# A change to a kernel

A Trainium2 kernel in Tile for eight cores. Each change is traced through the code before it is run; then its result is given, and at the end why.

## The inputs

From the reference program:

~~~python
D_MODEL = 1024
BATCH = 1
SEQ = 1024
DEPTH = 1
D_MIX = 2 * D_MODEL
D_SSD = D_MIX // 2
SSD_HEAD_DIM = 64
SSD_HEADS = D_SSD // SSD_HEAD_DIM
SSD_GROUPS = 4
SSD_STATE = 128
SSD_CONV = 4
SSD_CHUNK = 128
D_POOL = D_MIX - D_SSD
POOL_WINDOWS = (2, 4, 8, 16)
POOL_GROUPS = len(POOL_WINDOWS)
POOL_GROUP_DIM = D_POOL // POOL_GROUPS
D_XBC = D_SSD + 2 * SSD_GROUPS * SSD_STATE
D_IN_PROJ = D_SSD + D_XBC + SSD_HEADS + D_POOL
D_FF = 2816
N_MOD = 9
FFN_RES = 0.5
EPS = 1e-6
kernel_name = "hybrid_ssd_pool_macaron_adaln"
~~~

The reference program's inputs, by name, type and shape, before any split over the cores:

~~~text
x: bfloat16 [1, 1024, 1024]
c: bfloat16 [1, 1024]
w_ada: bfloat16 [1, 1024, 9216]
b_ada: bfloat16 [1, 9216]
ffn1_norm: bfloat16 [1, 1024]
ffn1_w_gate: bfloat16 [1, 1024, 2816]
ffn1_w_up: bfloat16 [1, 1024, 2816]
ffn1_w_down: bfloat16 [1, 2816, 1024]
mix_norm: bfloat16 [1, 1024]
w_in: bfloat16 [1, 1024, 4112]
conv_w: bfloat16 [1, 4, 2048]
conv_b: bfloat16 [1, 2048]
dt_bias: bfloat16 [1, 16]
a_log: bfloat16 [1, 16]
d_skip: bfloat16 [1, 16]
ssd_norm_w: bfloat16 [1, 1024]
pool_w: bfloat16 [1, 4, 256, 256]
pool_b: bfloat16 [1, 4, 256]
pool_scale: bfloat16 [1, 1024]
w_out: bfloat16 [1, 2048, 1024]
ffn2_norm: bfloat16 [1, 1024]
ffn2_w_gate: bfloat16 [1, 1024, 2816]
ffn2_w_up: bfloat16 [1, 1024, 2816]
ffn2_w_down: bfloat16 [1, 2816, 1024]
final_norm: bfloat16 [1024]
~~~

## The kernel

This version passes the check below. Parts that the changes do not touch are left out, as marked.

~~~python
import numpy as np
import concourse.bass as bass
from concourse import mybir
from concourse.libnrt import PhysicalAddress, get_dma_mask_from_physical, logical_to_physical_core_id
BF = mybir.dt.bfloat16
F32 = mybir.dt.float32
ACT = mybir.ActivationFunctionType
ALU = mybir.AluOpType
AX = mybir.AxisListType
POOL = mybir.EngineType.Pool
NODE = 128
GROUP = [list(range(8))]
ALL8 = ("core_a", "core_b", "hbm")
NW = 16
HALO = 16
NT = 128 * 2 + HALO
NO = 128 + HALO
EPS = 1e-6
KORDER = (0, 2, 1, 3, 4, 6, 5, 7)
INFLIGHT = 4
TA = 64
def input_shard_spec():
    return {
        "w_ada": (None, ALL8, None),
        "c": (None, ALL8),
        "ffn1_w_gate": (None, None, "hbm"),
        "ffn1_w_up": (None, None, "hbm"),
        "ffn1_w_down": (None, "hbm", None),
        "ffn2_w_gate": (None, None, "hbm"),
        "ffn2_w_up": (None, None, "hbm"),
        "ffn2_w_down": (None, "hbm", None),
    }
def phys_of(arm, r):
    lg = arm.logical - arm.logical % 8 + r
    return logical_to_physical_core_id(lg, arm.node_id_4 & 1, trn_type="TRN2")
def pair_send(tc, cc, sem, dst_of, src_of):
    for arm in tc.SwitchCoreId([POOL], n=2 * NODE):
        me = arm.logical % 8
        pd = phys_of(arm, me ^ 1)
        pa = PhysicalAddress.from_phys(pd)
        mask = get_dma_mask_from_physical(arm.pa.phys, pd)
        cc.remote_dma(dst_of(me), src_of(me), remote_sem=sem, pid=pa.pnc, routing_id=pa.rid, dma_engine_mask=mask)
def send_to_root(tc, cc, sem, dst_of, src, acquire):
    for arm in tc.SwitchCoreId([POOL], n=2 * NODE):
        me = arm.logical % 8
        pd = phys_of(arm, 0)
        pa = PhysicalAddress.from_phys(pd)
        if me:
            cc.remote_dma(dst_of(me), src, remote_sem=sem, pid=pa.pnc, routing_id=pa.rid, dma_engine_mask=get_dma_mask_from_physical(arm.pa.phys, pd))
        else:
            n = sum(bin(get_dma_mask_from_physical(phys_of(arm, r), pd)).count("1") for r in range(1, 8))
            cc.wait_inc(sem, n, acquire=acquire)
def kernel(tc, ins, outs):
    nc = tc.nc
    PE, DVE, SC, GP, SP = nc.tensor, nc.vector, nc.scalar, nc.gpsimd, nc.sync
# ... lines 56 to 63 left out
    with ExitStack() as es:
        cpool = es.enter_context(tc.sbuf_pool(name="const", bufs=1))
        wpool = es.enter_context(tc.sbuf_pool(name="wts", bufs=NW))
        work = es.enter_context(tc.sbuf_pool(name="work", bufs=1))
        rot = es.enter_context(tc.sbuf_pool(name="rot", bufs=3))
        psum = es.enter_context(tc.psum_pool(name="psum", bufs=6))
        paux = es.enter_context(tc.psum_pool(name="paux", bufs=2))
        def mm_tile(dt=F32):
            return psum.tile([128, 512 if dt == F32 else 1024], dt, name="mm", tag="mm")
        def aux_tile(dt=F32):
            return paux.tile([128, 512 if dt == F32 else 1024], dt, name="aux", tag="aux")
        rx1 = [work.tile([128, 2, NO], BF, name=f"rx1_{i}") for i in range(4)]
        st_rx = work.tile([128, 8, 132], BF, name="st_rx")
        prev = work.tile([128, 8, 128], BF, name="prev")
        h3p = [work.tile([128, 4, 128], BF, name=f"h3p{i}") for i in range(2)]
        rx2 = [work.tile([128, 8, TA], BF, name=f"rx2_{i}") for i in range(2)]
        fin = [work.tile([128, 8, 512], BF, name=f"fin_{i}") for i in range(2)]
        modA = work.tile([128, 8, 16], F32, name="modA")
        modB = work.tile([128, 8, 24], F32, name="modB")
        modC = work.tile([128, 8, 32], F32, name="modC")
# ... lines 84 to 87 left out
        ones_bf = cpool.tile([128, 128], BF, name="ones_bf")
        GP.memset(ones_bf[:], 1.0)
        wones = cpool.tile([128, 512], BF, name="wones")
        GP.memset(wones[:], 1.0)
        ident = cpool.tile([128, 128], BF, name="ident")
        GP.affine_select(out=ident[:], in_=ones_bf[:], pattern=[[1, 128]], compare_op=ALU.is_equal, fill=0.0, base=0, channel_multiplier=-1)
        epst = cpool.tile([128, 1], F32, name="epst")
        DVE.memset(epst[:], EPS)
        onet = cpool.tile([128, 1], F32, name="onet")
        DVE.memset(onet[:], 1.0)
        wadaA = wpool.tile([128, 2048], BF, name="wadaA", tag="w")
# ... lines 99 to 101 left out
        cvec = cpool.tile([128, 1], BF, name="cvec")
        SC.dma_start(out=cvec[:], in_=ins["c"].rearrange("o p -> p o"))
        SC.preload_act_table_set("natural_log_exp_and_others")
        xA = work.tile([128, 1024], BF, name="xA", tag="F")
        xB = work.tile([128, 1024], BF, name="xB", tag="G")
        xH = work.tile([HALO, 1024], BF, name="xH")
        pbase = (pid // 2) * 256
        hbase = ((pid // 2 + 3) % 4) * 256 + 240
        SP.dma_start(out=xH[:], in_=x2d[bass.ds(hbase, HALO), :])
        SP.dma_start(out=xA[:], in_=x2d[bass.ds(pbase, 128), :])
        SP.dma_start(out=xB[:], in_=x2d[bass.ds(pbase + 128, 128), :])
        v0 = cpool.tile([72, 128], BF, name="v0")
        SC.dma_start(out=v0[:], in_=ins["b_ada"][0].rearrange("(t p) -> t p", p=128))
        v1 = cpool.tile([112, 128], BF, name="v1")
        SC.dma_start(out=v1[0:8, :], in_=ins["ffn1_norm"][0].rearrange("(t p) -> t p", p=128))
        issued = []
        def load(out, in_):
            ins_ = SP.dma_start(out=out, in_=in_).ins
            if len(issued) >= INFLIGHT:
                tc.add_manual_dep(ins_, issued[-INFLIGHT].name, mybir.DependencyInfo(mybir.DependencyClass.Sync, mybir.DependencyReason.DATA), reason="few loads under way")
            issued.append(ins_)
        def load_cols(src, c0, n):
            w = wpool.tile([128, 8, 256], BF, name="wc", tag="w")
            v = src.rearrange("(k p) f -> p k f", p=128)
            if n < 64:
                load(w[:, :, 0:n], v[:, :, c0:c0 + n])
            else:
                for h in range(2):
                    load(w[:, 4 * h:4 * h + 4, 0:n], v[:, 4 * h:4 * h + 4, c0:c0 + n])
            return w
        def load_rows(src, k0, n):
            w = wpool.tile([128, 2, 1024], BF, name="wr", tag="w")
            v = src.rearrange("(k p) f -> p k f", p=128)
            for h in range(n):
                load(w[:, h, :], v[:, k0 + h, :])
            return w
        def keep_warm(n):
            ps = aux_tile()
            for _ in range(n):
                PE.matmul(ps[:], lhsT=ones_bf[:], rhs=wones[:], start=True, stop=True)
        csil = cpool.tile([128, 1], BF, name="csil")
        ctmp = cpool.tile([128, 1], F32, name="ctmp")
        SC.activation(ctmp[:], cvec[:], ACT.Exp, scale=-1.0)
        rcol = cpool.tile([128, 4], F32, name="rcol")
        DVE.memset(rcol[:], 1.0)
        DVE.tensor_scalar_add(ctmp[:], ctmp[:], 1.0)
        DVE.reciprocal(ctmp[:], ctmp[:])
        DVE.tensor_mul(csil[:], cvec[:], ctmp[:])
        modp = cpool.tile([128, 72], F32, name="modp")
        keep_warm(7)
        psm = aux_tile()
        for t in range(16):
            PE.matmul(psm[:, t:t + 1], lhsT=wadaA[:, t * 128:(t + 1) * 128], rhs=csil[:], start=True, stop=True)
        DVE.tensor_copy(modp[:, 0:16], psm[:, 0:16])
        inc = cc.remote_dma_broadcast_einops(modA[:], modp[:, 0:16], remote_sem=sems[0], repeat="R p f -> S p R f")
        cc.wait_inc(sems[0], inc, acquire=[modA[:]])
        xsq = work.tile([128, 1024], BF, name="xsq", tag="sq")
        xsq3 = work.tile([HALO, 1024], BF, name="xsq3", tag="L")
        xsq2 = work.tile([128, 1024], BF, name="xsq2", tag="K")
        SC.activation(xsq[:], xA[:], ACT.Square, accum_out=rcol[:, 0:1])
        DVE.scalar_tensor_tensor(xsq3[:], xH[:], 1.0, xH[:], ALU.mult, ALU.mult, accum_out=rcol[0:HALO, 1:2])
        SC.activation(xsq2[:, 512:1024], xB[:, 512:1024], ACT.Square, accum_out=rcol[:, 3:4])
        DVE.scalar_tensor_tensor(xsq2[:, 0:512], xB[:, 0:512], 1.0, xB[:, 0:512], ALU.mult, ALU.mult, accum_out=rcol[:, 2:3])
        DVE.tensor_add(rcol[:, 2:3], rcol[:, 2:3], rcol[:, 3:4])
        SC.activation(rcol[:, 0:3], rcol[:, 0:3], ACT.Ln, bias=epst[:], scale=1.0 / 1024)
        SC.activation(rcol[:, 0:3], rcol[:, 0:3], ACT.Exp, scale=-0.5)
        DVE.tensor_scalar_mul(xA[:], xA[:], rcol[:, 0:1])
        SC.activation(xB[:, 512:1024], xB[:, 512:1024], ACT.Copy, scale=rcol[:, 2:3])
        DVE.tensor_scalar_mul(xH[:], xH[:], rcol[0:HALO, 1:2])
        DVE.tensor_scalar_mul(xB[:, 0:512], xB[:, 0:512], rcol[:, 2:3])
        vecs = cpool.tile([128, 208], F32, name="vecs")
        psv = aux_tile(BF)
        PE.transpose(psv[:, 0:72], v0[:], ident[0:72, 0:72])
        PE.transpose(psv[:, 72:80], v1[0:8, :], ident[0:8, 0:8])
        DVE.tensor_copy(vecs[:, 0:80], psv[:, 0:80])
        bada = vecs[:, 0:72]
        n1w, mixw, n2w, finw = (vecs[:, 72 + 8 * i:80 + 8 * i] for i in range(4))
        cw = lambda k, t: vecs[:, 104 + 16 * k + t:105 + 16 * k + t]
        cb_ = lambda t: vecs[:, 168 + t:169 + t]
        ssdw = lambda t: vecs[:, 184 + t:185 + t]
        plb = lambda t: vecs[:, 192 + t:193 + t]
        pls = lambda t: vecs[:, 200 + t:201 + t]
        mod = cpool.tile([128, 72], F32, name="mod")
        sc1 = cpool.tile([128, 8], F32, name="sc1")
        DVE.tensor_reduce(out=mod[:, 0:16], in_=modA[:].rearrange("p r f -> p f r"), axis=AX.X, op=ALU.add)
        DVE.tensor_add(mod[:, 0:16], mod[:, 0:16], bada[:, 0:16])
        DVE.scalar_tensor_tensor(sc1[:], mod[:, 8:16], 1.0, n1w, ALU.add, ALU.mult)
        h1 = work.tile([128, 8, NT], BF, name="h1", tag="C")
        keep_warm(12)
        px = [mm_tile(BF) for _ in range(4)]
        pxo = lambda d, a, b: px[d // 2][:, (d % 2) * NT + a:(d % 2) * NT + b]
        for d in range(8):
            cs = slice(d * 128, (d + 1) * 128)
            PE.transpose(pxo(d, 0, HALO), xH[:, cs], ident[0:HALO, 0:HALO])
            PE.transpose(pxo(d, HALO, HALO + 128), xA[:, cs], ident[:])
        for d in KORDER:
            PE.transpose(pxo(d, HALO + 128, NT), xB[:, d * 128:(d + 1) * 128], ident[:])
        for d in KORDER:
            if d // 2 % 2:
                DVE.tensor_scalar(h1[:, d, :], pxo(d, 0, NT), sc1[:, d:d + 1], mod[:, d:d + 1], ALU.mult, ALU.add)
            else:
                SC.activation(h1[:, d, :], pxo(d, 0, NT), ACT.Identity, bias=mod[:, d:d + 1], scale=sc1[:, d:d + 1])
        triu = cpool.tile([128, 128], BF, name="triu")
        GP.affine_select(out=triu[:], in_=ones_bf[:], pattern=[[1, 128]], compare_op=ALU.is_ge, fill=0.0, base=0, channel_multiplier=-1)
        negm = cpool.tile([128, 4, 128], BF, name="negm")
        GP.memset(negm[:], 0.0)
        GP.affine_select(out=negm[:], in_=negm[:], pattern=[[0, 4], [1, 128]], compare_op=ALU.is_ge, fill=-1e30, base=0, channel_multiplier=-1)
        om = cpool.tile([128, 128], BF, name="om")
        GP.memset(om[:], 1.0 / 1024)
        og = cpool.tile([128, 128], BF, name="og")
        GP.memset(og[:], 1.0 / 256)
        sel = cpool.tile([96, 16, 128], BF, name="sel")
        GP.memset(sel[:], 0.0)
        for b in range(3):
            GP.affine_select(out=sel[:], in_=sel[:], pattern=[[1, 16], [0, 128]], compare_op=ALU.not_equal, fill=1.0, base=32 * b, channel_multiplier=-1)
        ah = cpool.tile([128, 2, 32], BF, name="ah")
# ... lines 218 to 220 left out
        hg1 = cpool.tile([128, 8], F32, name="hg1")
        hg3 = cpool.tile([128, 8], F32, name="hg3")
        sc2 = cpool.tile([128, 8], F32, name="sc2")
        sc3 = cpool.tile([128, 8], F32, name="sc3")
        g2 = mod[:, 40:48]
        v2 = cpool.tile([24, 128], BF, name="v2")
        rows = cpool.tile([128, 3, 16], BF, name="rows")
        pc = cpool.tile([128, 513], F32, name="pc")
        dg = cpool.tile([128, 8, 128], BF, name="dg")
        an = cpool.tile([128, 16], F32, name="an")
        xT = work.tile([128, 8, NO], BF, name="xT", tag="A")
        plbs = cpool.tile([128, 8], F32, name="plbs")
        late = {}
        def load_ada(part, c0, n):
            late[part] = []
            for c in range(c0, c0 + n, 16):
                m = min(16, c0 + n - c)
                w = wpool.tile([128, 2048], BF, name="wadaB", tag="w")
                late[part].append((w, c, m))
                for b in range(0, m, 8):
                    load(w[:, b * 128:b * 128 + 1024], ins["w_ada"][0][:, (c + b) * 128:(c + b) * 128 + 1024])
        def late_loads():
            load_ada(0, 16, 24)
            late["xO"] = xO = work.tile([128, 1024], BF, name="xO", tag="F")
            late["xOH"] = xOH = work.tile([HALO, 1024], BF, name="xOH", tag="xH2")
# ... lines 246 to 282 left out
        def late_vectors():
            DVE.tensor_reduce(out=mod[:, 16:40], in_=modB[:].rearrange("p r f -> p f r"), axis=AX.X, op=ALU.add)
            DVE.tensor_add(mod[:, 16:40], mod[:, 16:40], bada[:, 16:40])
            DVE.tensor_scalar_mul(hg1[:], mod[:, 16:24], 0.5)
            DVE.scalar_tensor_tensor(sc2[:], mod[:, 32:40], 1.0, mixw, ALU.add, ALU.mult)
        def last_vectors():
            DVE.tensor_reduce(out=mod[:, 40:72], in_=modC[:].rearrange("p r f -> p f r"), axis=AX.X, op=ALU.add)
            DVE.tensor_add(mod[:, 40:72], mod[:, 40:72], bada[:, 40:72])
            DVE.tensor_scalar_mul(hg3[:], mod[:, 64:72], 0.5)
            DVE.scalar_tensor_tensor(sc3[:], mod[:, 56:64], 1.0, n2w, ALU.add, ALU.mult)
        def diagonals():
            DVE.tensor_mul(plbs[:], vecs[:, 192:200], vecs[:, 200:208])
            dcol = cpool.tile([128, 8], F32, name="dcol")
            dv = rows[:, 2, :].rearrange("p (t two) -> p t two", two=2)
            DVE.tensor_copy(dcol[0:64, :], dv[0:64, :, 0])
            DVE.tensor_copy(dcol[64:128, :], dv[64:128, :, 1])
            for t in range(8):
                DVE.tensor_scalar_mul(dg[:, t, :], ident[:], dcol[:, t:t + 1])
        def gate(act, f, cols, pg, pu):
            n = cols.stop - cols.start
            sg = rot.tile([128, NT], BF, name="sg", tag="sg")
            SC.activation(sg[:, 0:n], pg[:, cols], ACT.Silu)
            DVE.tensor_mul(act[:, f, cols], pu[:, cols], sg[:, 0:n])
        wg, wu, wd = ins["ffn1_w_gate"][0], ins["ffn1_w_up"][0], ins["ffn1_w_down"][0]
        act1 = work.tile([128, 11, NT], BF, name="act1", tag="act")
        cw_ = [(load_cols(wg, 0, 256), load_cols(wu, 0, 256))]
        first = [mm_tile() for _ in range(2)]
        for i, k in enumerate(KORDER):
            for c, p in zip(cw_[0], first):
                PE.matmul(p[:, 0:NT], lhsT=c[:, k, 0:128], rhs=h1[:, k, :], start=(i == 0), stop=(i == 7))
        first += [mm_tile() for _ in range(2)]
        for c, p in zip(cw_[0], first[2:]):
            for k in range(8):
                PE.matmul(p[:, 0:NT], lhsT=c[:, k, 128:256], rhs=h1[:, k, :], start=(k == 0), stop=(k == 7))
        for f in range(2):
            gate(act1, f, slice(0, NT), *first[2 * f:2 * f + 2])
        for f in range(2, 11):
            if f % 2 == 0:
                ncol = 256 if f < 10 else 128
                cg, cu = load_cols(wg, f * 128, ncol), load_cols(wu, f * 128, ncol)
            cols = slice((f % 2) * 128, (f % 2) * 128 + 128)
# ... lines 324 to 332 left out
        tx1 = [work.tile([128, 2, NO], BF, name=f"tx1_{i}") for i in range(4)]
        def down1(i, off, tail=None):
            po = mm_tile()
            for j in range(2):
                d = 2 * i + j
                for k in range(11):
                    PE.matmul(po[:, j * NO:(j + 1) * NO], lhsT=wr[k // 2][:, k % 2, d * 128:(d + 1) * 128], rhs=act1[:, k, bass.ds(off, NO)], start=(k == 0), stop=(k == 10 and tail is None))
                if tail:
                    tail(po[:, j * NO:(j + 1) * NO], j)
            return po
# ... lines 343 to 352 left out
        xo = work.tile([128, 8, NO], F32, name="xo", tag="B")
        sq2 = work.tile([128, 8, NO], BF, name="sq2", tag="sq")
        pss = aux_tile()
        for i in range(4):
            cc.wait_inc(sems[2 + i], 16, acquire=[rx1[i][:]])
        for i in range(4):
            po = down1(i, par * 128, tail=lambda o, j: PE.matmul(o, lhsT=ident[:], rhs=rx1[i][:, j, :], start=False, stop=True))
            for j in range(2):
                d = 2 * i + j
                DVE.scalar_tensor_tensor(xo[:, d, :], po[:, j * NO:(j + 1) * NO], hg1[:, d:d + 1], xT[:, d, :], ALU.mult, ALU.add)
                SC.activation(sq2[:, d, :], xo[:, d, :], ACT.Square)
            for d in (range(2 * i - 2, 2 * i) if i < 3 else range(4, 8)):
                if d >= 0:
                    PE.matmul(pss[:, 0:NO], lhsT=om[:], rhs=sq2[:, d, :], start=(d == 0), stop=(d == 7))
        late_products(1)
        keep_warm(5)
        def rstd(rst, ps):
            SC.activation(rst, ps, ACT.Ln, bias=epst[:])
            SC.activation(rst, rst, ACT.Exp, scale=-0.5)
        def norm_apply(x, n, rst, sc, sh, out_of):
            for d in range(8):
                if d % 2 == 0:
                    t = rot.tile([128, NO], F32, name="xn", tag="xn")
                    DVE.scalar_tensor_tensor(t[:, 0:n], x[:, d, :], sc[:, d:d + 1], rst, ALU.mult, ALU.mult)
                    SC.activation(out_of(d), t[:, 0:n], ACT.Identity, bias=sh[:, d:d + 1])
                else:
                    t = rot.tile([128, NO], F32, name="xp", tag="xp")
# ... lines 380 to 384 left out
        rst2 = work.tile([128, NO], F32, name="rst2", tag="rst")
        rstd(rst2[:], pss[:, 0:NO])
        h2 = work.tile([128, 8, NO], BF, name="h2", tag="H")
# ... lines 388 to 398 left out
        dtv = cpool.tile([128, 16], F32, name="dtv")
        t16 = cpool.tile([128, 16], F32, name="t16")
        dt = cpool.tile([128, 16], F32, name="dt")
        adt = cpool.tile([128, 16], F32, name="adt")
        rr = cpool.tile([96, 128], BF, name="rr")
        nrr = cpool.tile([96, 128], BF, name="nrr")
        rd = cpool.tile([96, 128], F32, name="rd")
        rm = cpool.tile([96, 128], BF, name="rm")
        acs = cpool.tile([128, 32], F32, name="acs")
        dsv = cpool.tile([128, 16], F32, name="dsv")
        zs = work.tile([128, 8, 128], BF, name="zs", tag="G")
        st = work.tile([128, 8, 132], BF, name="st", tag="F")
        def decay_1():
            SC.activation(an[:], rows[:, 1, :], ACT.Exp)
            DVE.tensor_add(dtv[:], pdt[:, 0:16], rows[:, 0, :])
            DVE.scalar_tensor_tensor(t16[:], dtv[:], -1.0, dtv[:], ALU.mult, ALU.min)
            SC.activation(t16[:], t16[:], ACT.Exp)
            SC.activation(t16[:], t16[:], ACT.Ln, bias=onet[:])
        def decay_2():
            DVE.scalar_tensor_tensor(dt[:], dtv[:], 0.0, t16[:], ALU.max, ALU.add)
            DVE.scalar_tensor_tensor(adt[:], dt[:], -1.0, an[:], ALU.mult, ALU.mult)
            DVE.tensor_copy(ah[:, 0, 0:16], adt[:])
            DVE.tensor_sub(ah[:, 1, 0:16], adt[:], ah[:, 0, 0:16])
        def decay_3():
            prw = aux_tile()
            for b in range(3):
                for j in range(2):
                    PE.matmul(prw[32 * b:32 * b + 32, 0:128], lhsT=ah[:, j, :], rhs=triu[:], start=(j == 0), stop=(j == 1))
            DVE.tensor_copy(rr[:], prw[0:96, 0:128])
            DVE.tensor_sub(rd[:], prw[0:96, 0:128], rr[:])
            DVE.tensor_copy(rr[32:64, :], rd[32:64, :])
            DVE.tensor_copy(rm[64:96, :], rd[64:96, :])
            DVE.tensor_sub(rr[64:96, :], rd[64:96, :], rm[64:96, :])
            DVE.tensor_scalar_mul(nrr[:], rr[:], -1.0)
        def decay_4():
            pcs = aux_tile()
            PE.matmul(pcs[:, 0:16], lhsT=rr[:], rhs=sel[:, :, 0], start=True, stop=True)
            PE.matmul(pcs[:, 16:32], lhsT=rr[:, 127:128].broadcast_to([96, 128]), rhs=sel[:, :, 0], start=True, stop=True)
            DVE.tensor_copy(acs[:], pcs[:, 0:32])
            DVE.tensor_sub(dsv[:], acs[:, 16:32], acs[:, 0:16])
            SC.activation(dsv[:], dsv[:], ACT.Exp)
            DVE.tensor_mul(dsv[:], dsv[:], dt[:])
            ae = acs[:, 16:32].rearrange("p (a b) -> p a b", b=2)
            GP.tensor_copy(st[:, :, 128:130], ae)
            GP.tensor_sub(st[:, :, 130:132], ae, st[:, :, 128:130])
        xbc = work.tile([128, 16, 128], BF, name="xbc", tag="C")
        cvs = {}
        def project(t):
            if t % 2 == 0:
                cvs["w"] = load_cols(w_in, 1024 + t * 128, 256)
            ps = mm_tile()
            for k in range(8):
                PE.matmul(ps[:, 0:131], lhsT=cvs["w"][:, k, (t % 2) * 128:(t % 2) * 128 + 128], rhs=h2[:, k, 13:NO], start=(k == 0), stop=(k == 7))
            cvs[t] = ps
        def conv(*ts):
            os = []
            for t in ts:
                if t % 4 == 0:
                    cvs["cv"] = rot.tile([128, 4, 128], F32, name="cv", tag="cv")
                os.append(cvs["cv"][:, t % 4, :])
                SC.activation(os[-1], cvs[t][:, 0:128], ACT.Identity, bias=cb_(t), scale=cw(0, t))
            for k in range(1, 4):
                for t, o in zip(ts, os):
                    DVE.scalar_tensor_tensor(o, cvs[t][:, k:128 + k], cw(k, t), o, ALU.mult, ALU.add)
        def silu(t):
            SC.activation(xbc[:, t:t + 4, :], cvs["cv"][:], ACT.Silu)
        btok = work.tile([128, 4, 128], BF, name="btok", tag="I")
        xdt = work.tile([128, 16, 64], BF, name="xdt", tag="K")
        xds = work.tile([128, 16, 64], BF, name="xds", tag="L")
        ptk = {}
        def token_major(half):
            px = mm_tile(BF)
            for t in range(4):
                PE.transpose(px[:, t * 128:(t + 1) * 128], xbc[:, 4 * half + t, :], ident[:])
            hs = slice(8 * half, 8 * half + 8)
            ptk[half] = px[:, 0:512].rearrange("p (h c) -> p h c", c=64)
            DVE.tensor_mul(xds[:, hs, :], ptk[half], dsv[:, hs].unsqueeze(2).broadcast_to([128, 8, 64]))
        def x_dt(half):
            hs = slice(8 * half, 8 * half + 8)
            DVE.tensor_mul(xdt[:, hs, :], ptk[half], dt[:, hs].unsqueeze(2).broadcast_to([128, 8, 64]))
        def states(half):
            pst = mm_tile()
            for g in (2 * half, 2 * half + 1):
                o = pst[:, (g % 2) * 256:(g % 2) * 256 + 256]
                PE.matmul(o, lhsT=btok[:, g, :], rhs=xds[:, 4 * g:4 * g + 4, :], start=True, stop=True)
            SC.copy(st[:, 4 * half:4 * half + 4, 0:128], pst[:].rearrange("p (a b) -> p a b", b=128))
        u = work.tile([128, 8, NO], F32, name="u", tag="A")
        df = work.tile([128, 8, 128], BF, name="df", tag="M2")
        uw = {}
        def project_u(t):
            if t % 2 == 0:
                uw["w"] = load_cols(w_in, 3088 + t * 128, 256)
            ps = mm_tile()
            a = HALO + 1 - (2, 4, 8, 16)[t // 2]
            for k in range(8):
                PE.matmul(ps[:, a:NO], lhsT=uw["w"][:, k, (t % 2) * 128:(t % 2) * 128 + 128], rhs=h2[:, k, a:NO], start=(k == 0), stop=(k == 7))
            SC.copy(u[:, t, a:NO], ps[:, a:NO])
        def windows(g, eng):
            ug = u[:, 2 * g:2 * g + 2, :]
            cur, lo = ug, HALO + 1 - (2, 4, 8, 16)[g]
            for s in range(g + 1):
                step = 1 << s
                nlo = lo + step if s < g else HALO
                nxt = rot.tile([128, 2, NO], F32, name="pw", tag="pw")
                eng.tensor_add(nxt[:, :, nlo:NO], cur[:, :, nlo:NO], cur[:, :, nlo - step:NO - step])
                cur, lo = nxt, nlo
            pm = rot.tile([128, 2, 128], F32, name="pm", tag="pm")
            eng.tensor_mul(pm[:], cur[:, :, HALO:NO], pc[:, g * 128:(g + 1) * 128].unsqueeze(1).broadcast_to([128, 2, 128]))
            eng.tensor_sub(df[:, 2 * g:2 * g + 2, :], pm[:], ug[:, :, HALO:NO])
        def project_z(t):
            if t % 2 == 0:
                uw["z"] = load_cols(w_in, t * 128, 256)
            for k in range(8):
                PE.matmul(pz2[:, (t % 4) * 128:(t % 4) * 128 + 128], lhsT=uw["z"][:, k, (t % 2) * 128:(t % 2) * 128 + 128], rhs=h2[:, k, HALO:NO], start=(k == 0), stop=(k == 7))
        decay_1()
        project(8)
        project(9)
        pz2 = mm_tile()
        project_z(4)
        project_z(5)
        decay_2()
        decay_3()
        conv(8, 9)
        project_z(6)
        project_z(7)
        decay_4()
        project(10)
        project(11)
        conv(10, 11)
        for i, p in enumerate((pz, pz2)):
            SC.activation(zs[:, 4 * i:4 * i + 4, :], p[:].rearrange("p (a b) -> p a b", b=128), ACT.Silu)
        silu(8)
        project(12)
        project_u(6)
        project(13)
        conv(12, 13)
        project_u(7)
        windows(3, GP)
        project(14)
        project_u(4)
        project(15)
        conv(14, 15)
        silu(12)
        project_u(5)
        windows(2, GP)
        pb = mm_tile(BF)
        for g in range(4):
            PE.transpose(pb[:, g * 128:(g + 1) * 128], xbc[:, 8 + g, :], ident[:])
        SC.copy(btok[:], pb[:, 0:512])
        for t in (0, 2):
            project(t)
            project(t + 1)
            conv(t, t + 1)
        silu(0)
        project(4)
        project(5)
        conv(4, 5)
        token_major(0)
        project(6)
        project(7)
        conv(6, 7)
        silu(4)
        SC.preload_act_table_set("natural_log_exp_and_others")
        states(0)
        x_dt(0)
        project_u(2)
        token_major(1)
        project_u(3)
        states(1)
        inc = cc.remote_dma_broadcast_einops(st_rx[:], st[:], remote_sem=sems[6], rearrange="R p S f -> S p R f")
        cc.wait_inc(sems[6], inc, acquire=[st_rx[:]])
        x_dt(1)
        last_vectors()
        diagonals()
        project_u(0)
        project_u(1)
        dl = cpool.tile([128, 8, 2], F32, name="dl")
        hf = work.tile([128, 8, 128], F32, name="hf", tag="E")
        hb = work.tile([128, 8, 128], BF, name="hb", tag="J")
        DVE.memset(hf[:, 0, :], 0.0)
        DVE.tensor_add(dl[:], st_rx[:, :, 128:130], st_rx[:, :, 130:132])
        SC.activation(dl[:], dl[:], ACT.Exp)
        DVE.tensor_copy(hf[:, 1, :], st_rx[:, 0, 0:128])
        for c in range(1, 7):
            for hh in range(2):
                cs = slice(hh * 64, hh * 64 + 64)
                DVE.scalar_tensor_tensor(hf[:, c + 1, cs], hf[:, c, cs], dl[:, c, hh:hh + 1], st_rx[:, c, cs], ALU.mult, ALU.add)
            if c % 2 == 0:
                a = 0 if c == 2 else c
                SC.copy(hb[:, a:c + 2, :], hf[:, a:c + 2, :])
        inc = cc.remote_dma_broadcast_einops(prev[:], hb[:], remote_sem=sems[7], rearrange="R p S f -> S p R f")
        windows(1, GP)
        windows(0, GP)
        cc.wait_inc(sems[7], inc, acquire=[prev[:]])
        ed = work.tile([128, 16, 128], BF, name="ed", tag="act")
        scb = work.tile([128, 16, 128], BF, name="scb")
        sdb = work.tile([128, 16, 128], BF, name="sdb", tag="D")
        csd = work.tile([128, 16, 128], BF, name="csd", tag="M")
        cbb = work.tile([128, 4, 128], BF, name="cbb")
        pcb = aux_tile()
        for g in range(4):
            PE.matmul(pcb[:, g * 128:(g + 1) * 128], lhsT=xbc[:, 8 + g, :], rhs=xbc[:, 12 + g, :], start=True, stop=True)
        DVE.tensor_copy(cbb[:], pcb[:].rearrange("p (a b) -> p a b", b=128))
        for g in range(4):
            gs = slice(4 * g, 4 * g + 4)
            ps = mm_tile()
            PE.matmul(ps[:], lhsT=ident[:], rhs=negm[:].rearrange("p a b -> p (a b)"), start=True, stop=False)
            PE.matmul(ps[:], lhsT=nrr[:], rhs=sel[:, gs, :].rearrange("p a b -> p (a b)"), start=False, stop=False)
            for j in range(4):
                PE.matmul(ps[:, j * 128:(j + 1) * 128], lhsT=sel[:, 4 * g + j, :], rhs=rr[:], start=False, stop=(j == 3))
            SC.activation(ed[:, gs, :], ps[:].rearrange("p (a b) -> p a b", b=128), ACT.Exp)
            DVE.tensor_mul(scb[:, gs, :], ed[:, gs, :], cbb[:, g, :].unsqueeze(1).broadcast_to([128, 4, 128]))
        for g in range(4):
            gs = slice(4 * g, 4 * g + 4)
            ps = mm_tile()
            for j in range(4):
                PE.matmul(ps[:, j * 128:(j + 1) * 128], lhsT=sel[:, 4 * g + j, :], rhs=rr[:], start=True, stop=True)
            SC.activation(sdb[:, gs, :], ps[:].rearrange("p (a b) -> p a b", b=128), ACT.Exp)
            DVE.tensor_mul(csd[:, gs, :], sdb[:, gs, :], xbc[:, 12 + g, :].unsqueeze(1).broadcast_to([128, 4, 128]))
        pw = wpool.tile([128, 8, 256], BF, name="pwt", tag="w")
        SP.dma_start(out=pw[:], in_=ins["pool_w"][0].rearrange("g (k p) d -> p (g k) d", p=128))
        wo_p = [load_rows(ins["w_out"][0], 8 + k, 2) for k in range(0, 8, 2)]
        wo_s = [load_rows(ins["w_out"][0], k, 2) for k in range(0, 8, 2)]
        yg = work.tile([128, 8, 128], F32, name="yg", tag="B2")
        ysq = work.tile([128, 8, 128], BF, name="ysq", tag="F")
        rn = work.tile([128, 4, 128], F32, name="rn")
        ys = work.tile([128, 8, 128], BF, name="ys", tag="J")
        pys = []
        for half in range(2):
            ps = mm_tile()
            pys.append(ps)
            for t in range(4):
                tt = 4 * half + t
                PE.matmul(ps[:, t * 128:(t + 1) * 128], lhsT=dg[:, tt, :], rhs=xbc[:, tt, :], start=(t == 0), stop=False)
            for t in range(4):
                for j in range(2):
                    h = 8 * half + 2 * t + j
                    PE.matmul(ps[j * 64:(j + 1) * 64, t * 128:(t + 1) * 128], lhsT=xdt[:, h, :], rhs=scb[:, h, :], start=False, stop=False)
        yp = work.tile([128, 8, 128], BF, name="yp", tag="N")
        for g in (0, 1, 3, 2):
            ps = mm_tile()
            for dd in range(2):
                for k in range(2):
                    PE.matmul(ps[:, dd * 128:(dd + 1) * 128], lhsT=pw[:, 2 * g + k, dd * 128:(dd + 1) * 128], rhs=df[:, 2 * g + k, :], start=(k == 0), stop=(k == 1))
            for dd in range(2):
                t = 2 * g + dd
                if g % 2:
                    SC.activation(yp[:, t, :], ps[:, dd * 128:(dd + 1) * 128], ACT.Identity, bias=plbs[:, t:t + 1], scale=pls(t))
                else:
                    DVE.tensor_scalar(yp[:, t, :], ps[:, dd * 128:(dd + 1) * 128], plb(t), pls(t), ALU.add, ALU.mult)
# ... lines 649 to 661 left out
        def group_norm(half):
            for g in (2 * half, 2 * half + 1):
                for k in range(2):
                    PE.matmul(pn[:, g * 128:(g + 1) * 128], lhsT=og[:], rhs=ysq[:, 2 * g + k, :], start=(k == 0), stop=(k == 1))
            hs = slice(2 * half, 2 * half + 2)
            rstd(rn[:, hs, :], pn[:, half * 256:half * 256 + 256].rearrange("p (a b) -> p a b", b=128))
            for t in range(4 * half, 4 * half + 4):
                DVE.scalar_tensor_tensor(ys[:, t, :], yg[:, t, :], ssdw(t), rn[:, t // 2, :], ALU.mult, ALU.mult)
        x2 = work.tile([128, 8, 128], F32, name="x2")
        sq3 = work.tile([128, 8, 128], BF, name="sq3", tag="sq")
# ... lines 672 to 690 left out
        rst3 = work.tile([128, 128], F32, name="rst3", tag="rst")
        rstd(rst3[:], pss3[:, 0:128])
        h3o = [work.tile([128, 4, 128], BF, name=f"h3o{i}") for i in range(2)]
# ... lines 694 to 699 left out
        act2 = work.tile([128, 11, 256], BF, name="act2", tag="act")
# ... lines 701 to 703 left out
        first = [(mm_tile(), mm_tile()) for _ in range(3)]
# ... lines 705 to 725 left out
        xf = work.tile([128, 8, 128], F32, name="xf", tag="B")
        xm = work.tile([128, 8, TA], F32, name="xm", tag="B2")
        tx2 = [work.tile([128, 8, TA], BF, name=f"tx2_{i}") for i in range(2)]
        sqf = work.tile([128, 8, 128], BF, name="sqf", tag="sq")
        xw = work.tile([128, 8, 128], BF, name="xw", tag="H")
        rf = cpool.tile([128, 1], F32, name="rf")
        of = [work.tile([128, 512], BF, name=f"of{i}") for i in range(2)]
        def down2(ds, base, piece, own):
            po = mm_tile()
            for j, d in enumerate(ds):
                o = po[:, j * TA:(j + 1) * TA]
                for k in range(11):
                    PE.matmul(o, lhsT=wr[k // 2][:, k % 2, d * 128:(d + 1) * 128], rhs=act2[:, k, base:base + TA], start=(j == 0 and k == 0), stop=(not own and j == len(ds) - 1 and k == 10))
            if own:
                PE.matmul(po[:, 0:len(ds) * TA], lhsT=ident[:], rhs=rx2[piece][:, ds[0]:ds[-1] + 1, :].rearrange("p a b -> p (a b)"), start=False, stop=True)
            return po
        def to_partner(piece):
            po = down2(range(8), 128 + piece * TA, piece, False)
            SC.copy(tx2[piece][:], po[:].rearrange("p (a b) -> p a b", b=TA))
            pair_send(tc, cc, sems[10 + piece], lambda me: rx2[piece][:], lambda me: tx2[piece][:])
            cc.wait_inc(sems[10 + piece], 16, acquire=[rx2[piece][:]])
        def own_residual(piece):
            ts = slice(piece * TA, piece * TA + TA)
            for h0, n in ((0, 4), (4, 2), (6, 2)):
                hs = slice(h0, h0 + n)
                po = down2(range(h0, h0 + n), piece * TA, piece, True)
                DVE.tensor_mul(xm[:, hs, :], po[:, 0:n * TA].rearrange("p (a b) -> p a b", b=TA), hg3[:, hs].unsqueeze(2).broadcast_to([128, n, TA]))
                DVE.tensor_add(xf[:, hs, ts], xm[:, hs, :], x2[:, hs, ts])
                SC.activation(sqf[:, hs, ts], xf[:, hs, ts], ACT.Square)
                DVE.tensor_mul(xw[:, hs, ts], xf[:, hs, ts], finw[:, hs].unsqueeze(2).broadcast_to([128, n, TA]))
# ... lines 756 to 778 left out
~~~

## The check

Each version is built for the chip and then run in the instruction-level simulator with its race detector on. The run must end, and the outputs must be finite and agree with the reference within bounds. A version can fail by a data race, a semaphore race, a deadlock, NaN or inf, wrong values, a read of memory that it has not written, or a refusal by the build. The simulator fills memory that was never written with NaN and refuses most reads of bytes that still belong to an earlier tile. Tile gives a tile its slot at its first write; tiles of one tag take their slots in the order in which the code first writes them, while other ready work may be reordered; a deadlock over slots is found when the kernel is built.

## Change 1, to the kernel above

~~~diff
--- before.py
+++ after.py
@@ -16,7 +16,6 @@
 NT = 128 * 2 + HALO
 NO = 128 + HALO
 EPS = 1e-6
-KORDER = (0, 2, 1, 3, 4, 6, 5, 7)
 INFLIGHT = 4
 TA = 64
 def input_shard_spec():
@@ -115,10 +114,15 @@
         v1 = cpool.tile([112, 128], BF, name="v1")
         SC.dma_start(out=v1[0:8, :], in_=ins["ffn1_norm"][0].rearrange("(t p) -> t p", p=128))
         issued = []
+        def after(ins_, other, why):
+            tc.add_manual_dep(ins_, other.name, mybir.DependencyInfo(mybir.DependencyClass.Sync, mybir.DependencyReason.DATA), reason=why)
+        hold = []
         def load(out, in_):
             ins_ = SP.dma_start(out=out, in_=in_).ins
+            if len(issued) == 2 and hold:
+                after(ins_, hold[0], "the gather goes first")
             if len(issued) >= INFLIGHT:
-                tc.add_manual_dep(ins_, issued[-INFLIGHT].name, mybir.DependencyInfo(mybir.DependencyClass.Sync, mybir.DependencyReason.DATA), reason="few loads under way")
+                after(ins_, issued[-INFLIGHT], "few loads under way")
             issued.append(ins_)
         def load_cols(src, c0, n):
             w = wpool.tile([128, 8, 256], BF, name="wc", tag="w")
@@ -152,23 +156,25 @@
         psm = aux_tile()
         for t in range(16):
             PE.matmul(psm[:, t:t + 1], lhsT=wadaA[:, t * 128:(t + 1) * 128], rhs=csil[:], start=True, stop=True)
-        DVE.tensor_copy(modp[:, 0:16], psm[:, 0:16])
+        xsq3 = work.tile([HALO, 1024], BF, name="xsq3", tag="L")
+        DVE.scalar_tensor_tensor(xsq3[:], xH[:], 1.0, xH[:], ALU.mult, ALU.mult, accum_out=rcol[0:HALO, 1:2])
+        hold.append(DVE.tensor_copy(modp[:, 0:16], psm[:, 0:16]).ins)
         inc = cc.remote_dma_broadcast_einops(modA[:], modp[:, 0:16], remote_sem=sems[0], repeat="R p f -> S p R f")
         cc.wait_inc(sems[0], inc, acquire=[modA[:]])
         xsq = work.tile([128, 1024], BF, name="xsq", tag="sq")
-        xsq3 = work.tile([HALO, 1024], BF, name="xsq3", tag="L")
         xsq2 = work.tile([128, 1024], BF, name="xsq2", tag="K")
         SC.activation(xsq[:], xA[:], ACT.Square, accum_out=rcol[:, 0:1])
-        DVE.scalar_tensor_tensor(xsq3[:], xH[:], 1.0, xH[:], ALU.mult, ALU.mult, accum_out=rcol[0:HALO, 1:2])
+        SC.activation(rcol[:, 0:2], rcol[:, 0:2], ACT.Ln, bias=epst[:], scale=1.0 / 1024)
+        SC.activation(rcol[:, 0:2], rcol[:, 0:2], ACT.Exp, scale=-0.5)
         SC.activation(xsq2[:, 512:1024], xB[:, 512:1024], ACT.Square, accum_out=rcol[:, 3:4])
         DVE.scalar_tensor_tensor(xsq2[:, 0:512], xB[:, 0:512], 1.0, xB[:, 0:512], ALU.mult, ALU.mult, accum_out=rcol[:, 2:3])
+        DVE.tensor_scalar_mul(xA[:], xA[:], rcol[:, 0:1])
         DVE.tensor_add(rcol[:, 2:3], rcol[:, 2:3], rcol[:, 3:4])
-        SC.activation(rcol[:, 0:3], rcol[:, 0:3], ACT.Ln, bias=epst[:], scale=1.0 / 1024)
-        SC.activation(rcol[:, 0:3], rcol[:, 0:3], ACT.Exp, scale=-0.5)
-        DVE.tensor_scalar_mul(xA[:], xA[:], rcol[:, 0:1])
+        DVE.tensor_scalar_mul(xH[:], xH[:], rcol[0:HALO, 1:2])
+        SC.activation(rcol[:, 2:3], rcol[:, 2:3], ACT.Ln, bias=epst[:], scale=1.0 / 1024)
+        SC.activation(rcol[:, 2:3], rcol[:, 2:3], ACT.Exp, scale=-0.5)
+        DVE.tensor_scalar_mul(xB[:, 0:512], xB[:, 0:512], rcol[:, 2:3])
         SC.activation(xB[:, 512:1024], xB[:, 512:1024], ACT.Copy, scale=rcol[:, 2:3])
-        DVE.tensor_scalar_mul(xH[:], xH[:], rcol[0:HALO, 1:2])
-        DVE.tensor_scalar_mul(xB[:, 0:512], xB[:, 0:512], rcol[:, 2:3])
         vecs = cpool.tile([128, 208], F32, name="vecs")
         psv = aux_tile(BF)
         PE.transpose(psv[:, 0:72], v0[:], ident[0:72, 0:72])
@@ -190,17 +196,17 @@
         keep_warm(12)
         px = [mm_tile(BF) for _ in range(4)]
         pxo = lambda d, a, b: px[d // 2][:, (d % 2) * NT + a:(d % 2) * NT + b]
-        for d in range(8):
-            cs = slice(d * 128, (d + 1) * 128)
-            PE.transpose(pxo(d, 0, HALO), xH[:, cs], ident[0:HALO, 0:HALO])
-            PE.transpose(pxo(d, HALO, HALO + 128), xA[:, cs], ident[:])
-        for d in KORDER:
-            PE.transpose(pxo(d, HALO + 128, NT), xB[:, d * 128:(d + 1) * 128], ident[:])
-        for d in KORDER:
-            if d // 2 % 2:
-                DVE.tensor_scalar(h1[:, d, :], pxo(d, 0, NT), sc1[:, d:d + 1], mod[:, d:d + 1], ALU.mult, ALU.add)
-            else:
-                SC.activation(h1[:, d, :], pxo(d, 0, NT), ACT.Identity, bias=mod[:, d:d + 1], scale=sc1[:, d:d + 1])
+        def x_transposed(*ds):
+            for d in ds:
+                cs = slice(d * 128, (d + 1) * 128)
+                PE.transpose(pxo(d, 0, HALO), xH[:, cs], ident[0:HALO, 0:HALO])
+                PE.transpose(pxo(d, HALO, HALO + 128), xA[:, cs], ident[:])
+                PE.transpose(pxo(d, HALO + 128, NT), xB[:, cs], ident[:])
+            for d in ds:
+                if d // 2 % 2:
+                    DVE.tensor_scalar(h1[:, d, :], pxo(d, 0, NT), sc1[:, d:d + 1], mod[:, d:d + 1], ALU.mult, ALU.add)
+                else:
+                    SC.activation(h1[:, d, :], pxo(d, 0, NT), ACT.Identity, bias=mod[:, d:d + 1], scale=sc1[:, d:d + 1])
         triu = cpool.tile([128, 128], BF, name="triu")
         GP.affine_select(out=triu[:], in_=ones_bf[:], pattern=[[1, 128]], compare_op=ALU.is_ge, fill=0.0, base=0, channel_multiplier=-1)
         negm = cpool.tile([128, 4, 128], BF, name="negm")
@@ -227,6 +233,8 @@
         rows = cpool.tile([128, 3, 16], BF, name="rows")
         pc = cpool.tile([128, 513], F32, name="pc")
         dg = cpool.tile([128, 8, 128], BF, name="dg")
+        dgc = work.tile([128, 6, 4, 128], BF, name="dgc", tag="D2")
+        PECONV = (9, 11, 1, 3, 5, 7)
         an = cpool.tile([128, 16], F32, name="an")
         xT = work.tile([128, 8, NO], BF, name="xT", tag="A")
         plbs = cpool.tile([128, 8], F32, name="plbs")
@@ -290,6 +298,10 @@
             DVE.tensor_add(mod[:, 40:72], mod[:, 40:72], bada[:, 40:72])
             DVE.tensor_scalar_mul(hg3[:], mod[:, 64:72], 0.5)
             DVE.scalar_tensor_tensor(sc3[:], mod[:, 56:64], 1.0, n2w, ALU.add, ALU.mult)
+        def conv_diagonals(i):
+            for t in PECONV[2 * i:2 * i + 2]:
+                for k in range(4):
+                    DVE.tensor_scalar_mul(dgc[:, PECONV.index(t), k, :], ident[:], cw(k, t))
         def diagonals():
             DVE.tensor_mul(plbs[:], vecs[:, 192:200], vecs[:, 200:208])
             dcol = cpool.tile([128, 8], F32, name="dcol")
@@ -307,9 +319,16 @@
         act1 = work.tile([128, 11, NT], BF, name="act1", tag="act")
         cw_ = [(load_cols(wg, 0, 256), load_cols(wu, 0, 256))]
         first = [mm_tile() for _ in range(2)]
-        for i, k in enumerate(KORDER):
-            for c, p in zip(cw_[0], first):
-                PE.matmul(p[:, 0:NT], lhsT=c[:, k, 0:128], rhs=h1[:, k, :], start=(i == 0), stop=(i == 7))
+        def first_products(*ks):
+            for k in ks:
+                for c, p in zip(cw_[0], first):
+                    PE.matmul(p[:, 0:NT], lhsT=c[:, k, 0:128], rhs=h1[:, k, :], start=(k == 0), stop=(k == 7))
+        x_transposed(0, 1)
+        x_transposed(2, 3)
+        x_transposed(4, 5)
+        first_products(0, 2, 1)
+        x_transposed(6, 7)
+        first_products(3, 4, 6, 5, 7)
         first += [mm_tile() for _ in range(2)]
         for c, p in zip(cw_[0], first[2:]):
             for k in range(8):
@@ -361,6 +380,8 @@
                 d = 2 * i + j
                 DVE.scalar_tensor_tensor(xo[:, d, :], po[:, j * NO:(j + 1) * NO], hg1[:, d:d + 1], xT[:, d, :], ALU.mult, ALU.add)
                 SC.activation(sq2[:, d, :], xo[:, d, :], ACT.Square)
+            if i < 3:
+                conv_diagonals(i)
             for d in (range(2 * i - 2, 2 * i) if i < 3 else range(4, 8)):
                 if d >= 0:
                     PE.matmul(pss[:, 0:NO], lhsT=om[:], rhs=sq2[:, d, :], start=(d == 0), stop=(d == 7))
@@ -450,18 +471,30 @@
             for k in range(8):
                 PE.matmul(ps[:, 0:131], lhsT=cvs["w"][:, k, (t % 2) * 128:(t % 2) * 128 + 128], rhs=h2[:, k, 13:NO], start=(k == 0), stop=(k == 7))
             cvs[t] = ps
+        def taps(*ts):
+            for t in ts:
+                if t in PECONV:
+                    cvs[t, 0] = rot.tile([128, 131], BF, name="cp", tag="cp")
+                    SC.copy(cvs[t, 0][:], cvs[t][:, 0:131])
+                else:
+                    cvs[t, 0] = rot.tile([128, 128], F32, name="cv", tag="cv")
+                    SC.activation(cvs[t, 0][:], cvs[t][:, 0:128], ACT.Identity, bias=cb_(t), scale=cw(0, t))
         def conv(*ts):
-            os = []
+            for k in range(1, 4):
+                for t in ts:
+                    o = cvs[t, 0][:]
+                    DVE.scalar_tensor_tensor(o, cvs[t][:, k:128 + k], cw(k, t), o, ALU.mult, ALU.add)
+        def pe_conv(t):
+            ps = mm_tile()
+            for k in range(4):
+                PE.matmul(ps[:, 0:128], lhsT=dgc[:, PECONV.index(t), k, :], rhs=cvs[t, 0][:, k:128 + k], start=(k == 0), stop=(k == 3))
+            cvs[t, 1] = ps
+        def silu(*ts):
             for t in ts:
-                if t % 4 == 0:
-                    cvs["cv"] = rot.tile([128, 4, 128], F32, name="cv", tag="cv")
-                os.append(cvs["cv"][:, t % 4, :])
-                SC.activation(os[-1], cvs[t][:, 0:128], ACT.Identity, bias=cb_(t), scale=cw(0, t))
-            for k in range(1, 4):
-                for t, o in zip(ts, os):
-                    DVE.scalar_tensor_tensor(o, cvs[t][:, k:128 + k], cw(k, t), o, ALU.mult, ALU.add)
-        def silu(t):
-            SC.activation(xbc[:, t:t + 4, :], cvs["cv"][:], ACT.Silu)
+                if t in PECONV:
+                    SC.activation(xbc[:, t, :], cvs[t, 1][:, 0:128], ACT.Silu, bias=cb_(t))
+                else:
+                    SC.activation(xbc[:, t, :], cvs[t, 0][:], ACT.Silu)
         btok = work.tile([128, 4, 128], BF, name="btok", tag="I")
         xdt = work.tile([128, 16, 64], BF, name="xdt", tag="K")
         xds = work.tile([128, 16, 64], BF, name="xds", tag="L")
@@ -513,65 +546,104 @@
         decay_1()
         project(8)
         project(9)
+        taps(8, 9)
         pz2 = mm_tile()
         project_z(4)
-        project_z(5)
         decay_2()
         decay_3()
-        conv(8, 9)
+        conv(8)
+        project_z(5)
+        project(10)
+        project(11)
+        taps(10, 11)
+        decay_4()
+        conv(10)
         project_z(6)
         project_z(7)
-        decay_4()
-        project(10)
-        project(11)
-        conv(10, 11)
+        pe_conv(9)
+        pe_conv(11)
+        silu(8, 9, 10, 11)
+        project(0)
+        project(1)
+        taps(0, 1)
+        conv(0)
+        project_u(6)
         for i, p in enumerate((pz, pz2)):
             SC.activation(zs[:, 4 * i:4 * i + 4, :], p[:].rearrange("p (a b) -> p a b", b=128), ACT.Silu)
-        silu(8)
-        project(12)
-        project_u(6)
-        project(13)
-        conv(12, 13)
-        project_u(7)
-        windows(3, GP)
-        project(14)
-        project_u(4)
-        project(15)
-        conv(14, 15)
-        silu(12)
-        project_u(5)
-        windows(2, GP)
+        project(2)
+        pe_conv(1)
+        project(3)
+        taps(2, 3)
+        conv(2)
+        silu(0, 1)
         pb = mm_tile(BF)
         for g in range(4):
             PE.transpose(pb[:, g * 128:(g + 1) * 128], xbc[:, 8 + g, :], ident[:])
         SC.copy(btok[:], pb[:, 0:512])
-        for t in (0, 2):
-            project(t)
-            project(t + 1)
-            conv(t, t + 1)
-        silu(0)
+        project_u(7)
+        windows(3, GP)
         project(4)
+        pe_conv(3)
         project(5)
-        conv(4, 5)
-        token_major(0)
+        taps(4, 5)
+        conv(4)
+        silu(2, 3)
         project(6)
         project(7)
-        conv(6, 7)
-        silu(4)
-        SC.preload_act_table_set("natural_log_exp_and_others")
+        taps(6, 7)
+        token_major(0)
+        conv(6)
+        pe_conv(5)
+        pe_conv(7)
+        silu(4, 5, 6, 7)
+        project_u(4)
         states(0)
-        x_dt(0)
-        project_u(2)
+        project_u(5)
         token_major(1)
-        project_u(3)
+        project(12)
+        project(13)
         states(1)
         inc = cc.remote_dma_broadcast_einops(st_rx[:], st[:], remote_sem=sems[6], rearrange="R p S f -> S p R f")
         cc.wait_inc(sems[6], inc, acquire=[st_rx[:]])
+        taps(12, 13)
+        conv(12, 13)
+        project(14)
+        project(15)
+        taps(14, 15)
+        conv(14, 15)
+        silu(12, 13, 14, 15)
+        SC.preload_act_table_set("natural_log_exp_and_others")
+        x_dt(0)
         x_dt(1)
+        for t in (2, 3, 0, 1):
+            project_u(t)
         last_vectors()
         diagonals()
-        project_u(0)
-        project_u(1)
+        ed = work.tile([128, 16, 128], BF, name="ed", tag="act")
+        scb = work.tile([128, 16, 128], BF, name="scb")
+        sdb = work.tile([128, 16, 128], BF, name="sdb", tag="D")
+        csd = work.tile([128, 16, 128], BF, name="csd", tag="M")
+        cbb = work.tile([128, 4, 128], BF, name="cbb")
+        pcb = aux_tile()
+        for g in range(4):
+            PE.matmul(pcb[:, g * 128:(g + 1) * 128], lhsT=xbc[:, 8 + g, :], rhs=xbc[:, 12 + g, :], start=True, stop=True)
+        SC.copy(cbb[:], pcb[:].rearrange("p (a b) -> p a b", b=128))
+        def scores(g):
+            gs = slice(4 * g, 4 * g + 4)
+            ps = mm_tile()
+            PE.matmul(ps[:], lhsT=ident[:], rhs=negm[:].rearrange("p a b -> p (a b)"), start=True, stop=False)
+            PE.matmul(ps[:], lhsT=nrr[:], rhs=sel[:, gs, :].rearrange("p a b -> p (a b)"), start=False, stop=False)
+            for j in range(4):
+                PE.matmul(ps[:, j * 128:(j + 1) * 128], lhsT=sel[:, 4 * g + j, :], rhs=rr[:], start=False, stop=(j == 3))
+            SC.activation(ed[:, gs, :], ps[:].rearrange("p (a b) -> p a b", b=128), ACT.Exp)
+            DVE.tensor_mul(scb[:, gs, :], ed[:, gs, :], cbb[:, g, :].unsqueeze(1).broadcast_to([128, 4, 128]))
+        def decayed_c(g):
+            gs = slice(4 * g, 4 * g + 4)
+            ps = mm_tile()
+            for j in range(4):
+                PE.matmul(ps[:, j * 128:(j + 1) * 128], lhsT=sel[:, 4 * g + j, :], rhs=rr[:], start=True, stop=True)
+            SC.activation(sdb[:, gs, :], ps[:].rearrange("p (a b) -> p a b", b=128), ACT.Exp)
+            DVE.tensor_mul(csd[:, gs, :], sdb[:, gs, :], xbc[:, 12 + g, :].unsqueeze(1).broadcast_to([128, 4, 128]))
         dl = cpool.tile([128, 8, 2], F32, name="dl")
         hf = work.tile([128, 8, 128], F32, name="hf", tag="E")
         hb = work.tile([128, 8, 128], BF, name="hb", tag="J")
@@ -587,34 +659,14 @@
                 a = 0 if c == 2 else c
                 SC.copy(hb[:, a:c + 2, :], hf[:, a:c + 2, :])
         inc = cc.remote_dma_broadcast_einops(prev[:], hb[:], remote_sem=sems[7], rearrange="R p S f -> S p R f")
-        windows(1, GP)
-        windows(0, GP)
+        windows(2, GP)
         cc.wait_inc(sems[7], inc, acquire=[prev[:]])
-        ed = work.tile([128, 16, 128], BF, name="ed", tag="act")
-        scb = work.tile([128, 16, 128], BF, name="scb")
-        sdb = work.tile([128, 16, 128], BF, name="sdb", tag="D")
-        csd = work.tile([128, 16, 128], BF, name="csd", tag="M")
-        cbb = work.tile([128, 4, 128], BF, name="cbb")
-        pcb = aux_tile()
         for g in range(4):
-            PE.matmul(pcb[:, g * 128:(g + 1) * 128], lhsT=xbc[:, 8 + g, :], rhs=xbc[:, 12 + g, :], start=True, stop=True)
-        DVE.tensor_copy(cbb[:], pcb[:].rearrange("p (a b) -> p a b", b=128))
+            scores(g)
         for g in range(4):
-            gs = slice(4 * g, 4 * g + 4)
-            ps = mm_tile()
-            PE.matmul(ps[:], lhsT=ident[:], rhs=negm[:].rearrange("p a b -> p (a b)"), start=True, stop=False)
-            PE.matmul(ps[:], lhsT=nrr[:], rhs=sel[:, gs, :].rearrange("p a b -> p (a b)"), start=False, stop=False)
-            for j in range(4):
-                PE.matmul(ps[:, j * 128:(j + 1) * 128], lhsT=sel[:, 4 * g + j, :], rhs=rr[:], start=False, stop=(j == 3))
-            SC.activation(ed[:, gs, :], ps[:].rearrange("p (a b) -> p a b", b=128), ACT.Exp)
-            DVE.tensor_mul(scb[:, gs, :], ed[:, gs, :], cbb[:, g, :].unsqueeze(1).broadcast_to([128, 4, 128]))
-        for g in range(4):
-            gs = slice(4 * g, 4 * g + 4)
-            ps = mm_tile()
-            for j in range(4):
-                PE.matmul(ps[:, j * 128:(j + 1) * 128], lhsT=sel[:, 4 * g + j, :], rhs=rr[:], start=True, stop=True)
-            SC.activation(sdb[:, gs, :], ps[:].rearrange("p (a b) -> p a b", b=128), ACT.Exp)
-            DVE.tensor_mul(csd[:, gs, :], sdb[:, gs, :], xbc[:, 12 + g, :].unsqueeze(1).broadcast_to([128, 4, 128]))
+            decayed_c(g)
+        windows(1, DVE)
+        windows(0, DVE)
         pw = wpool.tile([128, 8, 256], BF, name="pwt", tag="w")
         SP.dma_start(out=pw[:], in_=ins["pool_w"][0].rearrange("g (k p) d -> p (g k) d", p=128))
         wo_p = [load_rows(ins["w_out"][0], 8 + k, 2) for k in range(0, 8, 2)]
@@ -635,7 +687,7 @@
                     h = 8 * half + 2 * t + j
                     PE.matmul(ps[j * 64:(j + 1) * 64, t * 128:(t + 1) * 128], lhsT=xdt[:, h, :], rhs=scb[:, h, :], start=False, stop=False)
         yp = work.tile([128, 8, 128], BF, name="yp", tag="N")
-        for g in (0, 1, 3, 2):
+        for g in (3, 1, 0, 2):
             ps = mm_tile()
             for dd in range(2):
                 for k in range(2):
~~~

### Trace

1. Hunks in order:
- `KORDER` is deleted.
- `load` gains `after` and `hold`: the third load waits on a DVE copy.
- `xsq3` (tag "L") and its statistic move before the `modp` copy. The `rcol` Ln/Exp splits into columns 0:2 and column 2.
- The transposes become `x_transposed(*ds)`, interleaved with `first_products`; tag "mm".
- New `dgc` (work, tag "D2", 6144 bytes per partition) and `PECONV`; `conv_diagonals(i)` runs inside the down1 loop.
- `taps`, `conv`, `pe_conv`, `silu` replace the old convolution. rot tag "cv" shrinks to [128,128] F32; tag "cp" is new.
- The projection sequence is reordered. `ed`, `scb`, `cbb` and `pcb` move up, `cbb` is filled by ScalarE, and `scores` and `decayed_c` are defined.
- `windows(2)` stays on GP while 1 and 0 move to DVE; the pool output order is (3,1,0,2).

2. Does the hold form a cycle? `len(issued) == 2 and hold` fires once, on the third load. The first printed calls are `load_cols(wg, 0, 256)` and the wu one, after `hold.append(...)`: two loads for gate, and load 3 is the first half of up. The held copy needs `psm`, hence `wadaA` and `csil`, neither of which passes through `load` in printed lines. The `xsq3` operation ahead of it needs only `xH` and `rcol`. The `INFLIGHT` chain points backwards only: load 4 waits on load 0. No edge returns to the copy.

3. Is every `rcol` byte ready? `DVE.memset(rcol[:], 1.0)` covers column 1 rows 16 to 127. The xH accumulator writes rows 0:16 and the xA Square writes column 0; then Ln and Exp take 0:2. Columns 2 and 3 are written, added, and put through Ln/Exp before xB is scaled. Both squares of xB precede both scalings of it, and xA's Square precedes xA's multiply. Values match the old form. Same-engine read-after-write on DVE is unsafe without a wait, as the Trainium skill's VectorE page says, but Tile emits those waits from its tracked accesses.

4. Can six mm slots hold px and first? First writes run px0, px1, px2, first0, first1, px3: exactly six. `first += ...` adds a seventh and an eighth, which need px releases; those come from the instructions that write h1, already issued. `first_products(0, 2, 1)` reads h1 0..2, written by calls (0,1) and (2,3). `(3, 4, 6, 5, 7)` follows `x_transposed(6, 7)`. Start falls on k=0 (first) and stop on k=7 (last), each product owning its bank. Transposes write even runs (16, 128, 128) at even offsets 0, 16, 144 and +272, so every 2-byte pair is an aligned word.

5. Is `cw(k,t)` written before `conv_diagonals`? It reads vecs 104..167. v1 has 112 rows, which fit columns 72..183, and `mixw` (80:88), used by `late_vectors`, falls in the same span. `late_vectors` also makes `hg1`, which the same down1 loop reads. `late_transposes` is left out; the printed layout supports readiness, but the line itself is unseen. The three calls i=0,1,2 fill (9,11), (1,3), (5,7): all six indices that `PECONV.index(t)` can name.

6. Is `pe_conv` the same convolution? `project` writes 0:131, `SC.copy` moves 131 columns to `cp`, and the matmuls take `k:128+k`; k=3 ends at 131. The stationary operand is diagonal, so each channel is scaled by its tap. The accumulation is one group in its own bank, start at k=0 and stop at k=3. `cb_(t)` enters as the Silu bias. Operands are bf16 in SBUF; odd starts are element-aligned. The new rounding is x to bf16, the size already accepted for xbc.

7. "cp" has 3 slots. First writes are 9, 11, 1, 3, 5, 7. Tiles 9 and 11 end at `pe_conv(9)` and `pe_conv(11)`; 1 and 3 each end before the next tile; 5 and 7 overlap. Two live at most.

8. "cv" has 3 slots. First writes are 8, 10, 0, 2, 4, 6, 12, 13, 14, 15. Early on two are live: {8,10}, {0,2}, {2,4}, {4,6}. At the end `taps(12, 13)` and `taps(14, 15)` both precede `silu(12, 13, 14, 15)`: four live in code order. Does tap 15 block for ever? It needs 12's slot, whose last reader is Silu 12. Silu 12 needs conv 12, which needs p12 and tap 12; none depends on tap 15. Silu 12 is therefore ready work on ScalarE that may go ahead of the blocked tap. A cycle would appear only if ScalarE's order were frozen as written, and the stated scheduling allows reordering. This remains the chief deadlock doubt.

9. mm in the long sequence: at `pe_conv(11)` live are pz, pz2, c9, c11. p0 and p1 come after the silus in code order, and zs then releases pz and pz2. From `token_major(0)` its px lives until `x_dt(0)`; with c5, c7 there are three, and p6, p7 are already read. After `token_major(1)`: ptk0, ptk1, p12, p13, pst, five. pst goes at the SC.copy, p12/p13 after conv, then p14, p15: four. Then x_dt releases both. Six slots suffice.

10. Are reads after writes in the new sequence? `pb` transposes xbc 8..11 after `silu(8, 9, 10, 11)`. `token_major(0)` follows silus 0..3, `token_major(1)` follows 4..7; `dsv` comes from `decay_4`. `pcb` reads xbc 12..15 after their silu. The `st` broadcast follows `states(0)`, `states(1)` and the GP writes of 128:132. Shared weights: `cvs["w"]` changes only at even t and the odd partner always precedes the next even; `uw["z"]` and `uw["w"]` are separate keys.

11. Windows: `windows(2, GP)` reads u 4,5, written well before; 1 and 0 read u 0..3 after their projections. All operands are in SBUF, legal for GP and DVE, and start at partition 0, so the different-quadrant hang does not arise. df for g=3,1,0,2 is complete before its matmuls. Sems 6 and 7 keep one send and one wait each.

12. Space: dgc adds 6144, "cp" about 864, and "cv" returns 3×1536 = 4608, a net growth near 2400 bytes. Printed tiles before the change add to about 209152 (wts 65536, work 109600, const 16256, rot 17760) against about 212,800, leaving about 1,200 after growth for hidden tiles. Those are unseen, and "D2" could be shared with one, so the total cannot be formed. It stays a real doubt.

13. Weighing: no printed line gives a race, an unwritten read or wrong arithmetic. The riskiest new access is tap 15 into the fourth live "cv" tile, closed by Silu 12 depending only on `conv(12, 13)`. Residual risks rank as slot deadlock, then space, then the unseen timing of the vecs columns. A pass is expected.

Verdict before the run: it passes the check (chance of passing: 70 in 100).

### Result

The version deadlocked.

~~~text
concourse.bass_interp.DeadlockException: Deadlock detected!
Tile cv_2524 (needed by I-2525, InstActivation from kernel.py::481) is waiting for a slot of tag 'cv' (without tag= or offset=, a tile's tag is its name) of pool 'rot' (bufs=3); all of that tag's slots are held by cv_2491, cv_2493, cv_2522.
Tile mm_2565 (needed by I-2566, InstMatmult from kernel.py::527) is waiting for a slot of tag 'mm' (without tag= or offset=, a tile's tag is its name) of pool 'psum' (bufs=6); all of that tag's slots are held by mm_2408, mm_2458, mm_2504, mm_2513, mm_2542, mm_2552.
Tile wc_3804 (needed by I-3805, InstDMACopy from kernel.py::121) is waiting for a slot of tag 'w' of pool 'wts' (bufs=16); all of that tag's slots are held by pwt_2721, wc_2562, wc_3564, wc_3567, wc_3570, wc_3573, wc_3724, wc_3727, wr_2723, wr_2726, wr_2729, wr_2732, wr_2735, wr_2738, wr_2741, wr_2744.
If the tiles on a line above must be live at the same time, raise bufs= for their tag or give some of them another tag.
Core 0, ins I-2527, InstTensorScalarPtr from kernel.py::486 deadlocked waiting for instruction I-2525, InstActivation from kernel.py::481 to complete in instruction I-2527
Core 0, ins I-2528, InstTensorScalarPtr from kernel.py::486 deadlocked waiting for instruction I-2527, InstTensorScalarPtr from kernel.py::486 to start in instruction I-2528
Core 0, ins I-2529, InstTensorScalarPtr from kernel.py::486 deadlocked waiting for instruction I-2527, InstTensorScalarPtr from kernel.py::486 to complete in instruction I-2529
Core 0, ins I-2529, InstTensorScalarPtr from kernel.py::486 deadlocked waiting for instruction I-2525, InstActivation from kernel.py::481 to complete in instruction I-2529
Core 0, ins I-2531, InstTensorS
~~~

## Trying a fix

Step 8 counted four live "cv" tiles but let Silu 12 pass the blocked tap; the run shows no such escape. `taps(12, 13)` writes cv_2491 and cv_2493, `taps(14, 15)` writes cv_2522 and then needs cv_2524 for I-2525, with `bufs=3`. The slots of 12 and 13 are freed by their Silus, which `silu(12, 13, 14, 15)` places behind that activation on the same ScalarE queue. I-2527 to I-2529 are conv products waiting behind it; the "mm" and "w" lines are most simply read as its followers, as the `SC.copy` calls of `project_u` and `x_dt` stand later. The message is cut after these. The single late `silu` call set it off. A repair can issue Silus 12 and 13 before tap 15; doing so directly after `conv(12, 13)` costs no space, unlike a fourth slot. Other `taps` calls keep at most two live.

~~~diff
--- before.py
+++ after.py
@@ -608,9 +608,10 @@
         taps(12, 13)
         conv(12, 13)
+        silu(12, 13)
         project(14)
         project(15)
         taps(14, 15)
         conv(14, 15)
-        silu(12, 13, 14, 15)
+        silu(14, 15)
         SC.preload_act_table_set("natural_log_exp_and_others")
         x_dt(0)
~~~

With Silus 12 and 13 ahead of taps 14 and 15, at most two "cv" tiles are live in ScalarE order, so every later tap finds a slot. Both Silus need only `conv(12, 13)`, and they write separate columns of `xbc`. No byte is added. The "mm" count stays within six: two transposed tiles, p14, p15 and two `u` products, whose copies now proceed. A fault after this point, such as in the moved scores or windows, could still have been hidden. Chance of passing: 82 in 100.

The patched version passed the check.

The run confirms that two Silus placed before taps 14 and 15 end the slot deadlock, and that nothing behind it failed the check; the patched version was not run on a chip. The patch cures the fault.

## Why change 1 failed

A tile's slot is free only after its last access, here the read by its Silu, and an instruction that needs no data of a blocked one may still be kept behind it. The message bears this out: slots stay held although Silu 12 needs nothing of tile 15. Before the change the `[128, 4, 128]` tile held four blocks of channels, so 12 to 15 took one slot, and one Silu at the end could free it.

On a chip. The build stops while the instructions are being ordered, so no program exists and nothing reaches a chip.

The trace in hindsight. Step 8 reached the fault and closed it wrongly. It called Silu 12 "ready work on ScalarE that may go ahead of the blocked tap": being free of data dependence on tap 15 was taken as proof that the scheduler would pick it.

The stated rule says only that other ready work may be reordered. It does not promise that an instruction standing later on the same engine will be issued to free a slot. Step 13 ranked slot deadlock first and still forecast a pass on the same assumption.

Step 9's "Six slots suffice" stands: the message shows all six "mm" tiles held because their readers stand behind the blocked tap, and the patched version passes with six. It also passes with `dgc` and its tag "D2" as written, so step 12's space doubt did not come true. Step 7's count of two live "cp" tiles stands.

To carry over. When a change splits one rotating tile into one tile per item, count the tiles first written before the read that frees the oldest. If the count exceeds `bufs` and the freeing read stands after the blocked write on the same engine, do not rely on reordering to rescue it.
